# A change to a kernel

A Trainium2 kernel in Tile for eight cores. Each change is traced through the code before it is run; then its result is given, and at the end why.

## The inputs

From the reference program:

~~~python
D_MODEL = 1024
BATCH = 1
SEQ = 256
DEPTH = 2
CHUNK = 64
N_A = DEPTH // 2
N_B = DEPTH - N_A
N_DENSE = (DEPTH + 1) // 2
N_MOE = DEPTH // 2
GMLP_CHUNK = 128
A_FFN = 6 * D_MODEL
A_HALF = A_FFN // 2
A_GROUPS = 8
A_GROUP_DIM = A_HALF // A_GROUPS
B_HEAD_DIM = 64
B_HEADS = D_MODEL // B_HEAD_DIM
Q_BLOCK = 128
D_FF = ((8 * D_MODEL // 3 + 255) // 256) * 256
N_EXPERTS = 8
TOP_K = 2
D_EXPERT = 7 * D_MODEL // 2
RMS_EPS = 1e-6
NEG_INF = -1e30
kernel_name = "yoco_gmlp_fox_moe_trunk"
_drawn_inputs = setup_float32
def setup_float32(seed: int = 0) -> dict:
    key = jax.random.key(0)
    ks = jax.random.split(key, 24)
    def dense(k, shape, fan_in, s=1.0):
        return jax.random.normal(k, shape, jnp.float32) * (s * fan_in ** -0.5)
    def gain(k, shape):
        return 1.0 + 0.02 * jax.random.normal(k, shape, jnp.float32)
    return {
        "x": jax.random.normal(ks[0], (BATCH, SEQ, D_MODEL), jnp.float32),
        "a_norm_g": gain(ks[1], (N_A, D_MODEL)),
        "a_w_in": dense(ks[2], (N_A, D_MODEL, A_FFN), D_MODEL),
        "a_v_norm_g": gain(ks[3], (N_A, A_HALF)),
        "a_w_spatial": dense(ks[4], (N_A, A_GROUPS, GMLP_CHUNK, GMLP_CHUNK), GMLP_CHUNK, 0.5),
        "a_b_spatial": 1.0 + 0.1 * jax.random.normal(ks[5], (N_A, A_GROUPS, GMLP_CHUNK), jnp.float32),
        "a_w_out": dense(ks[6], (N_A, A_HALF, D_MODEL), A_HALF),
        "f_norm_g": gain(ks[7], (N_DENSE, D_MODEL)),
        "f_w_in": dense(ks[8], (N_DENSE, D_MODEL, 2 * D_FF), D_MODEL),
        "f_w_out": dense(ks[9], (N_DENSE, D_FF, D_MODEL), D_FF),
        "kv_norm_g": gain(ks[10], (D_MODEL,)),
        "kv_w": dense(ks[11], (D_MODEL, 2 * D_MODEL + B_HEADS), D_MODEL),
        "kv_b_f": 4.0 + 0.1 * jax.random.normal(ks[12], (B_HEADS,), jnp.float32),
        "k_norm_g": gain(ks[13], (B_HEAD_DIM,)),
        "b_norm_g": gain(ks[14], (N_B, D_MODEL)),
        "b_w_in": dense(ks[15], (N_B, D_MODEL, 2 * D_MODEL), D_MODEL),
        "q_norm_g": gain(ks[16], (N_B, B_HEAD_DIM)),
        "b_w_out": dense(ks[17], (N_B, D_MODEL, D_MODEL), D_MODEL),
        "m_norm_g": gain(ks[18], (N_MOE, D_MODEL)),
        "m_w_router": dense(ks[19], (N_MOE, D_MODEL, N_EXPERTS), D_MODEL),
        "m_w_in": dense(ks[20], (N_MOE, N_EXPERTS, D_MODEL, 2 * D_EXPERT), D_MODEL),
        "m_w_out": dense(ks[21], (N_MOE, N_EXPERTS, D_EXPERT, D_MODEL), D_EXPERT),
    }
def setup_float32(seed=0):
    import zlib
    import numpy as np
    out = dict(_drawn_inputs(seed))
    spreads = {}
    factors = {'a_v_norm_g': 3.438,
     'kv_norm_g': 8.0,
     'kv_b_f': 3.807,
     'k_norm_g': 5.066,
     'b_norm_g': 4.507,
     'q_norm_g': 8.0,
     'm_norm_g': 2.68}
    for name, (base, spread) in spreads.items():
        noise = np.random.default_rng([zlib.crc32(name.encode()), seed]).standard_normal(out[name].shape)
        drawn = base * np.exp(spread * noise) if base else spread * noise
        out[name] = __import__('jax').numpy.asarray(drawn.astype(out[name].dtype))
    for name, factor in factors.items():
        out[name] = (out[name] * factor).astype(out[name].dtype)
    return out
def setup_inputs():
    return {k: jnp.asarray(v).astype(jnp.bfloat16) for k, v in setup_float32(0).items()}
~~~

## The kernel

This version passes the check below. Parts that the changes do not touch are left out, as marked.

~~~python
import numpy as np
import concourse.bass as bass
from concourse import mybir
F32 = mybir.dt.float32
BF = mybir.dt.bfloat16
F16 = mybir.dt.float16
AF = mybir.ActivationFunctionType
OP = mybir.AluOpType
AX = mybir.AxisListType
GROUPS = [list(range(8))]
EPS = 1e-6
NEG = -1e30
CAP = 96
def input_shard_spec():
    e = ("core_a", "core_b", "hbm")
    return {
        "a_v_norm_g": (None, e),
        "a_w_spatial": (None, e, None, None),
        "a_b_spatial": (None, e, None),
        "a_w_out": (None, e, None),
        "f_norm_g": (None, e),
        "f_w_out": (None, e, None),
# ... lines 23 to 29 left out
def kernel(tc, ins, outs):
    nc = tc.nc
    V, S, G, PE, SP = nc.vector, nc.scalar, nc.gpsimd, nc.tensor, nc.sync
# ... lines 33 to 36 left out
    psum = es.enter_context(tc.psum_pool(name="psum", bufs=1))
    P0 = es.enter_context(tc.sbuf_pool(name="p0", bufs=1))
    PW = es.enter_context(tc.sbuf_pool(name="pw", bufs=1))
    def mm_ps(shape, dt=F32, tag="mm", bufs=4):
        return psum.tile(shape, dt, name="ps_" + tag, tag=tag, bufs=bufs)
    loads = []
    def load(dst, src, depth=3, q=None):
        i = (q or SP).dma_start(out=dst, in_=src)
        if depth is None:
            return i
        loads.append(i)
        if len(loads) > depth:
            tc.add_manual_dep(
                i.ins, loads[-1 - depth].ins.name,
                mybir.DependencyInfo(mybir.DependencyClass.Sync, mybir.DependencyReason.DATA),
                reason="bound the loads in flight",
            )
        return i
    def after(inst, anchor):
        tc.add_manual_dep(
            inst.ins, anchor.ins.name,
            mybir.DependencyInfo(mybir.DependencyClass.NoSync, mybir.DependencyReason.SCHED_ONLY),
            reason="order on the engine",
        )
        return inst
    ea = ExitStack()
    PK = ea.enter_context(tc.sbuf_pool(name="pk", bufs=1))
    eb = ExitStack()
    PA = eb.enter_context(tc.sbuf_pool(name="pa", bufs=1))
    S.preload_act_table_set("gelu_and_others")
    xtok = PA.tile([128, 2, 1024], BF, name="xtok", tag="snd1")
    x2 = ins["x"][0].rearrange("(c p) d -> p c d", p=128)
    wvs = [PW.tile([128, 4, 384], BF, name="wv%d" % i, tag="wi%s6" % "ab"[i]) for i in range(2)]
    wus = [PW.tile([128, 4, 384], BF, name="wu%d" % i, tag="wi%s7" % "ab"[i]) for i in range(2)]
    win = ins["a_w_in"][0].rearrange("(k p) n -> p k n", p=128)
    small = PA.tile([128, 8], BF, name="ga_bf")
    wsp = PA.tile([128, 128], BF, name="wsp")
    bsp = PA.tile([128, 128], BF, name="bsp")
    gvb = PA.tile([128, 3], BF, name="gvb")
    awo01 = PW.tile([128, 2, 1024], BF, name="awo01", tag="wod0")
    awo2 = PA.tile([128, 1, 1024], BF, name="awo2")
    awo = [awo01[:, 0, :], awo01[:, 1, :], awo2[:, 0, :]]
    awo_s = ins["a_w_out"][0].rearrange("(k p) n -> p k n", p=128)
    xown = PA.tile([128, 2, 128], BF, name="xown")
    gfb = PA.tile([128, 1], BF, name="gfb")
    gkv = PK.tile([128, 2, 8], BF, name="gkv")
    bfb = PK.tile([128, 2], BF, name="bfb")
    gkq = PK.tile([128, 2], BF, name="gkq")
    gmb = PK.tile([128, 1], BF, name="gmb")
    wrb = PK.tile([128, 8], BF, name="wrb")
    sel = P0.tile([128, 8], F32, name="sel")
# ... lines 88 to 99 left out
    for k in range(3):
        load(awo[k], awo_s[:, k, :])
    load(gfb[:], ins["f_norm_g"][0].unsqueeze(1), None)
    load(gkv[:, 0, :], ins["kv_norm_g"][:].rearrange("(k p) -> p k", p=128), None)
    load(gkv[:, 1, :], ins["b_norm_g"][0].rearrange("(k p) -> p k", p=128), None)
    kvraw = PA.tile([128, 8, 514], BF, name="kvraw")
# ... lines 106 to 112 left out
    fwi = PA.tile([128, 8, 704], BF, name="fwi")
# ... lines 114 to 122 left out
    fwo_t = PA.tile([128, 3, 1024], BF, name="fwo")
    fwo = [fwo_t[:, k, :] for k in range(3)]
    KF = [(0, 128), (128, 128), (256, 96)]
    for k, (o, n) in enumerate(KF):
        load(fwo_t[:n, k, :], ins["f_w_out"][0, o:o + n, :])
    load(gmb[:], ins["m_norm_g"][0].unsqueeze(1), None)
    load(wrb[:], ins["m_w_router"][0], None)
    load(sel[:], eye8[bass.ds(pid, 1), :].flatten().partition_broadcast(128), None)
    wo = PK.tile([128, 8, 128], BF, name="wo", tag="wo")
    load(wo[:], ins["b_w_out"][0].rearrange("(k p) n -> p k n", p=128))
    NJ = 14
    wia = [None] * NJ
    wib = [None] * NJ
    mwi = ins["m_w_in"][0, 0].rearrange("(k p) n -> p k n", p=128)
    mwo = ins["m_w_out"][0, 0].rearrange("(k p) n -> p k n", p=128)
    wod = [None] * NJ
    def load_in(j, pool):
        wia[j] = pool.tile([128, 8, 256], BF, name="wia%d" % j, tag="wia%d" % j)
        wib[j] = pool.tile([128, 8, 256], BF, name="wib%d" % j, tag="wib%d" % j)
        for k in (0, 4):
            load(wia[j][:, k:k + 4, :], mwi[:, k:k + 4, j * 256:j * 256 + 256])
            load(wib[j][:, k:k + 4, :], mwi[:, k:k + 4, 3584 + j * 256:3584 + j * 256 + 256])
    def load_out(j, pool, tag=None):
        wod[j] = pool.tile([128, 2, 1024], BF, name="wod%d" % j, tag=tag or "wod%d" % j)
        for k in range(2):
            load(wod[j][:, k, :], mwo[:, 2 * j + k, :])
    NE, NO1 = 8, 1
    for j in range(6):
        load_in(j, PW)
    E = mybir.EngineType
    es.enter_context(tc.manual_schedule(engines={E.PE, E.Activation, E.DVE, E.Pool}))
    nsel = P0.tile([2, 2, 128], F16, name="nsel")
    mh = P0.tile([128, 4], F32, name="mh")
    G.memset(mh[:], -0.5)
    idf = P0.tile([128, 128], F32, name="idf")
# ... lines 158 to 161 left out
    idb = P0.tile([128, 128], BF, name="idb")
    V.tensor_copy(idb[:], idf[:])
    idh = P0.tile([128, 128], F16, name="idh")
    V.tensor_copy(idh[:], idf[:])
    ones = P0.tile([128, 128], F32, name="ones")
    G.memset(ones[:], 1.0)
    tri = P0.tile([128, 128], F32, name="tri")
    G.memset(tri[:], 1.0)
    G.affine_select(out=tri[:], in_=tri[:], compare_op=OP.is_ge, fill=0.0, base=0, pattern=[[1, 128]], channel_multiplier=-1)
    stri = P0.tile([128, 128], F32, name="stri")
    G.memset(stri[:], 1.0)
    G.affine_select(out=stri[:], in_=stri[:], compare_op=OP.is_gt, fill=0.0, base=0, pattern=[[1, 128]], channel_multiplier=-1)
    cmask = P0.tile([128, 128], F32, name="cmask")
    G.memset(cmask[:], 0.0)
    G.affine_select(out=cmask[:], in_=cmask[:], compare_op=OP.is_ge, fill=NEG, base=0, pattern=[[-1, 128]], channel_multiplier=1)
    cmb = P0.tile([128, 128], BF, name="cmb")
    V.tensor_copy(cmb[:], cmask[:])
    iot = P0.tile([128, CAP], F32, name="iot")
    G.iota(iot[:], pattern=[[1, CAP]], base=0, channel_multiplier=0, allow_small_or_imprecise_dtypes=True)
    ga = PA.tile([128, 8], F32, name="ga")
    V.tensor_copy(ga[:], small[:])
    gv = PA.tile([128, 3], F32, name="gv")
    gf = PA.tile([128, 1], F32, name="gf")
    bB = PA.tile([128, 128], F32, name="bB")
    def rstd_of(ss, n, pool, nm):
        r = pool.tile([128, 1], F32, name=nm)
        V.tensor_scalar(r[:], ss, 1.0 / n, EPS, op0=OP.mult, op1=OP.add)
        G.tensor_tensor(r[:], r[:], mh[:, 0:1], op=OP.pow)
        return r
    def bcast_row(r, pool, nm):
        diag = pool.tile([128, 128], F32, name=nm + "_d", tag="diag")
        V.tensor_scalar(diag[:], idf[:], r[:], None, op0=OP.mult)
        ps = mm_ps([128, 128], tag="sm", bufs=2)
        PE.matmul(ps[:], lhsT=ones[:], rhs=diag[:], start=True, stop=True)
        R = pool.tile([128, 128], F32, name=nm, tag="R" + nm[-1])
        S.activation(R[:], ps[:], AF.Copy)
        return R
    class Block:
        def __init__(self, stream, outs):
            self.cm = tc.collective(replica_groups=GROUPS, shared_outs=outs, sems=len(outs), stream=stream)
            self.cc, self.outs, self.open = self.cm.__enter__(), outs, True
        def send(self, i, src, kind, pat):
            inc = self.cc.remote_dma_broadcast_einops(self.outs[i], src, remote_sem=self.cc.sems[i], **{kind: pat})
            self.cc.wait_inc(self.cc.sems[i], inc, acquire=[self.outs[i]])
            if self.open:
                self.cm.__exit__(None, None, None)
                self.open = False
    AG = "R p f -> S p R f"
    A2A = "R p S f -> S p R f"
    wT = PA.tile([128, 128], BF, name="wT")
    xhi = PK.tile([128, 8, 256], F16, name="xhi", tag="big0")
    xlo = PK.tile([128, 8, 256], F16, name="xlo", tag="big1")
    resid = PA.tile([128, 2, 128], F32, name="res0")
    rx = [None, None]
    def x_norm(c):
        scr = PA.tile([128, 1024], F32, name="scr", tag="snd0")
        ssx = PA.tile([128, 1], F32, name="ssx%d" % c)
        S.activation(scr[:], xtok[:, c, :], AF.Square, accum_out=ssx[:])
        rx[c] = rstd_of(ssx[:], 1024, PA, "rx%d" % c)
    def x_tr(c, q):
        sl = slice(c * 128, c * 128 + 128)
        pst = mm_ps([128, 4, 128], BF, tag="sm" if c else "tp", bufs=2)
        for i in range(4):
            k = q * 4 + i
            PE.transpose(pst[:, i, :], xtok[:, c, k * 128:k * 128 + 128], idb[:])
        for i in range(4):
            k = q * 4 + i
            S.activation(xhi[:, k, sl], pst[:, i, :], AF.Copy, scale=ga[:, k:k + 1])
        for i in range(4):
            k = q * 4 + i
            V.scalar_tensor_tensor(xlo[:, k, sl], pst[:, i, :], ga[:, k:k + 1], xhi[:, k, sl], op0=OP.mult, op1=OP.subtract)
    def own_and_w():
        pst = mm_ps([128, 3, 128], BF, tag="tp", bufs=2)
        PE.transpose(pst[:, 2, :], wsp[:], idb[:])
        for c in range(2):
            PE.transpose(pst[:, c, :], xown[:, c, :], idb[:])
        V.tensor_copy(resid[:], pst[:, 0:2, :])
        V.tensor_copy(wT[:], pst[:, 2, :])
        V.memset(wT[64:128, 0:64], 0.0)
    ssa = [PA.tile([128, 8, 1], F32, name="ssa%d" % c) for c in range(2)]
    vg, uu, pv, Rx = [None] * 2, [None] * 2, [None] * 2, [None] * 2
    def v_mm(c, ks):
        sl = slice(c * 128, c * 128 + 128)
        if ks[0] == 0:
            pv[c] = mm_ps([128, 384])
        for k in ks:
            PE.matmul(pv[c][:], lhsT=xhi[:, k, sl], rhs=wvs[k // 4][:, k % 4, :], start=(k == 0), stop=False)
            PE.matmul(pv[c][:], lhsT=xlo[:, k, sl], rhs=wvs[k // 4][:, k % 4, :], start=False, stop=(k == 7))
    def v_act(c):
        vg[c] = PA.tile([128, 384], F32, name="vg%d" % c, tag="vg%d" % c)
        S.activation(vg[c][:], pv[c][:], AF.Gelu, scale=rx[c][:])
        scr = PA.tile([128, 384], F32, name="scr2", tag="snd1")
        ssv = PA.tile([128, 1], F32, name="ssv%d" % c)
        V.scalar_tensor_tensor(scr[:], vg[c][:], 1.0, vg[c][:], op0=OP.mult, op1=OP.mult, accum_out=ssv[:])
        b1.send(c, ssv[:], "repeat", AG)
    def u_part(c, ms):
        sl = slice(c * 128, c * 128 + 128)
        if uu[c] is None:
            uu[c] = PA.tile([128, 3, 128], F32, name="uu%d" % c, tag="uu%d" % c)
        for m in ms:
            ps = mm_ps([128, 128])
            for k in range(8):
                PE.matmul(ps[:], lhsT=wus[k // 4][:, k % 4, m * 128:m * 128 + 128], rhs=xhi[:, k, sl], start=(k == 0), stop=False)
                PE.matmul(ps[:], lhsT=wus[k // 4][:, k % 4, m * 128:m * 128 + 128], rhs=xlo[:, k, sl], start=False, stop=(k == 7))
            up = PA.tile([128, 128], F32, name="up", tag="up", bufs=2)
            V.tensor_tensor(up[:], ps[:], Rx[c][:], op=OP.mult)
            S.activation(uu[c][:, m, :], up[:], AF.Gelu)
    snd = [None, None]
    rcv = [PA.tile([128, 8, 128], F32, name="rcv%d" % c) for c in range(2)]
    hTf = [PA.tile([128, 8, 129], F32, name="fT%d" % c) for c in range(2)]
    b1 = Block("b1", [ssa[0][:], ssa[1][:], rcv[0][:], rcv[1][:], hTf[0][:], hTf[1][:]])
    def out_partial(c, whi, wlo, wmat, kts, hook=None):
        n = len(kts)
        snd[c] = PA.tile([128, 8, 128], F32, name="snd%d" % c, tag="snd%d" % c)
        pss = [mm_ps([128, 2, 128]) for _ in range(4)]
        for ks in (range(n - 1), range(n - 1, n)):
            for hh in range(4):
                if hook is not None and ks[0] == n - 1 and hh in hook:
                    hook[hh]()
                for i in range(2):
                    d = hh * 2 + i
                    for k in ks:
                        kn = kts[k][1]
                        w = wmat[k][:kn, d * 128:d * 128 + 128]
                        PE.matmul(pss[hh][:, i, :], lhsT=w, rhs=whi[:kn, k, :], start=(k == 0 and i == 0), stop=False)
                        PE.matmul(pss[hh][:, i, :], lhsT=w, rhs=wlo[:kn, k, :], start=False, stop=(k == n - 1 and i == 1))
                if ks[0] == n - 1:
                    S.copy(snd[c][:, hh * 2:hh * 2 + 2, :], pss[hh][:])
    rv = [None, None]
    def v_norm(c, ssa):
        ssum = PA.tile([128, 1], F32, name="ssum%d" % c)
        V.tensor_reduce(ssum[:], ssa[:, :, 0], axis=AX.X, op=OP.add)
        rv[c] = rstd_of(ssum[:], 3072, PA, "rv%d" % c)
    def mid_v(c):
        vhi = PA.tile([128, 3, 128], F16, name="vhi%d" % c)
        vlo = PA.tile([128, 3, 128], F16, name="vlo%d" % c)
        ps = mm_ps([128, 3, 128])
        for m in range(3):
            vm = vg[c][:, m * 128:m * 128 + 128]
            S.activation(vhi[:, m, :], vm, AF.Copy, scale=rv[c][:])
            V.scalar_tensor_tensor(vlo[:, m, :], vm, rv[c][:], vhi[:, m, :], op0=OP.mult, op1=OP.subtract)
            PE.matmul(ps[:, m, :], lhsT=vhi[:, m, :], rhs=wT[:], start=True, stop=False)
            PE.matmul(ps[:, m, :], lhsT=vlo[:, m, :], rhs=wT[:], start=False, stop=True)
        return ps
    def mid_t(c, ps):
        thi = PA.tile([128, 3, 128], F16, name="thi%d" % c, tag="thi%d" % c)
        tlo = PA.tile([128, 3, 128], F16, name="tlo%d" % c, tag="tlo%d" % c)
        t2s = []
        for m in range(3):
            tt = PA.tile([128, 128], F32, name="tt", tag="tt", bufs=2)
            V.scalar_tensor_tensor(tt[:], ps[:, m, :], gv[:, m:m + 1], bB[:], op0=OP.mult, op1=OP.add)
            t2 = PA.tile([128, 128], F32, name="t2", tag="t2", bufs=3)
            V.tensor_tensor(t2[:], tt[:], uu[c][:, m, :], op=OP.mult)
            S.activation(thi[:, m, :], t2[:], AF.Copy)
            t2s.append(t2)
            if m:
                V.tensor_tensor(tlo[:, m - 1, :], t2s[m - 1][:], thi[:, m - 1, :], op=OP.subtract)
        V.tensor_tensor(tlo[:, 2, :], t2s[2][:], thi[:, 2, :], op=OP.subtract)
        return thi, tlo
    h = [[resid[:, c, :] for c in range(2)]]
    def send_partial(c, stage):
        blk, i = stage
        blk.send(i + c, snd[c][:], "rearrange", A2A)
    def reduce_scatter(c, nm, pool, lvl):
        red = PA.tile([128, 128], F32, name="red%d" % c)
        V.tensor_reduce(red[:], rcv[c][:].rearrange("p r t -> p t r"), axis=AX.X, op=OP.add)
        hn = pool.tile([128, 128], F32, name=nm + "%d" % c)
        V.tensor_tensor(hn[:], red[:], h[lvl][c], op=OP.add)
        if len(h) == lvl + 1:
            h.append([None, None])
        h[lvl + 1][c] = hn[:]
        return hn
    def share_a(c, hn, g, nm, pool):
        payf = pool.tile([128, 129], F32, name=nm + "p%d" % c)
        pay = payf[:].bitcast(F16)
        sq = pool.tile([128, 128], F32, name=nm + "q%d" % c)
        S.activation(sq[:], hn[:], AF.Square)
        if g is None:
            V.tensor_copy(pay[:, 0:128], hn[:])
            V.tensor_tensor(pay[:, 128:256], hn[:], pay[:, 0:128], op=OP.subtract)
        else:
            V.tensor_scalar(pay[:, 0:128], hn[:], g[:], None, op0=OP.mult)
            V.scalar_tensor_tensor(pay[:, 128:256], hn[:], g[:], pay[:, 0:128], op0=OP.mult, op1=OP.subtract)
        return payf, sq
    def share_b(c, payf, sq, nm, stage):
        ps = mm_ps([128, 1], tag="sm", bufs=2)
        PE.matmul(ps[:], lhsT=sq[:], rhs=ones[:, 0:1], start=True, stop=True)
        S.copy(payf[:, 128:129], ps[:])
        blk, i, dst = stage
        blk.send(i + c, payf[:], "repeat", AG)
        return dst[c][:].bitcast(F16), dst[c]
    def mean_sq(hT, pool, nm):
        ms = pool.tile([128, 1], F32, name=nm)
        V.tensor_reduce(ms[:], hT[:, :, 128], axis=AX.X, op=OP.add)
        return ms
    gkvf = PK.tile([128, 2, 8], F32, name="gkvf")
    gq = PK.tile([128, 1], F32, name="gq")
    gkqf = PK.tile([128, 2], F32, name="gkqf")
    bff = PK.tile([128, 2], F32, name="bff")
    gm = PK.tile([128, 1], F32, name="gm")
    wr = PK.tile([128, 8], F32, name="wr")
    w1 = PK.tile([128, 8, 514], F16, name="w1", tag="w1")
    w2 = PK.tile([128, 8, 258], F16, name="w2", tag="w2")
    def small_gains():
        V.tensor_copy(gkqf[:], gkq[:])
        V.scalar_tensor_tensor(gq[:], gkqf[:, 0:1], 0.125, gkqf[:, 1:2], op0=OP.mult, op1=OP.mult)
        V.tensor_copy(bff[:], bfb[:])
        V.tensor_copy(gm[:], gmb[:])
        V.tensor_copy(wr[:], wrb[:])
    def fold(ks):
        for k in ks:
            S.activation(w1[:, k, 0:258], kvraw[:, k, 0:258], AF.Copy, scale=gkvf[:, 0, k:k + 1])
            V.tensor_scalar(w1[:, k, 258:514], kvraw[:, k, 258:514], gkvf[:, 1, k:k + 1], None, op0=OP.mult)
            V.scalar_tensor_tensor(w2[:, k, 130:258], kvraw[:, k, 258:386], gkvf[:, 1, k:k + 1], w1[:, k, 258:386], op0=OP.mult, op1=OP.subtract)
            V.scalar_tensor_tensor(w2[:, k, 0:130], kvraw[:, k, 0:130], gkvf[:, 0, k:k + 1], w1[:, k, 0:130], op0=OP.mult, op1=OP.subtract)
    MF = [(0, 128), (128, 128), (256, 96)]
    fps = [[None] * 3, [None] * 3]
    Rf = [None, None]
    fhi, flo = [None, None], [None, None]
    rf = [None, None]
    def f_norm_a(c):
        rf[c] = rstd_of(mean_sq(hs[c], PA, "msf%d" % c)[:], 1024, PA, "rf%d" % c)
    def f_norm_b(c):
        Rf[c] = bcast_row(rf[c], PA, "Rf%d" % c)
    def f_mm(c, m, ys=(0, 1)):
        o, n = MF[m]
        if ys[0] == 0:
            fps[c][m] = mm_ps([128, 2, 128])
        for y in ys:
            for k in range(8):
                for z in range(2):
                    PE.matmul(fps[c][m][:n, y, :], lhsT=fwi[:, k, y * 352 + o:y * 352 + o + n], rhs=hT[c][:, k, z * 128:z * 128 + 128], start=(k == 0 and z == 0), stop=(k == 7 and z == 1))
    def f_gate(c, m, filler=None):
        o, n = MF[m]
        if m == 0:
            fhi[c] = PA.tile([128, 3, 128], F16, name="fhi%d" % c, tag="thi%d" % c)
            flo[c] = PA.tile([128, 3, 128], F16, name="flo%d" % c, tag="tlo%d" % c)
        ab = PA.tile([128, 2, 128], F32, name="fab", tag="vg%d" % (m % 2))
        V.tensor_tensor(ab[:n], fps[c][m][:n], Rf[c][:n].unsqueeze(1).to_broadcast([n, 2, 128]), op=OP.mult)
        sut = PA.tile([128, 3, 128], F32, name="sut", tag="uu%d" % (m % 2))
        s, u, t = sut[:, 0, :], sut[:, 1, :], sut[:, 2, :]
        S.activation(s[:n], ab[:n, 0, :], AF.Tanh, scale=0.5)
        V.scalar_tensor_tensor(u[:n], ab[:n, 0, :], 0.5, ab[:n, 1, :], op0=OP.mult, op1=OP.mult)
        V.scalar_tensor_tensor(t[:n], s[:n], 1.0, u[:n], op0=OP.add, op1=OP.mult)
        S.activation(fhi[c][:n, m, :], t[:n], AF.Copy)
        if filler is not None:
            filler()
        V.tensor_tensor(flo[c][:n, m, :], t[:n], fhi[c][:n, m, :], op=OP.subtract)
    KA = [(0, 128), (128, 128), (256, 128)]
    hT, hT2, hs, hs2 = [[None, None] for _ in range(4)]
    warm_n = [0]
    def warm(n):
        ps = mm_ps([128, 4, 128], tag="sm", bufs=2)
        for _ in range(n):
            PE.matmul(ps[:], lhsT=idb[:], rhs=idb[:].unsqueeze(1).to_broadcast([128, 4, 128]), start=True, stop=True)
    def finish_a(c, nm, pool, lvl, g, key):
        hn = reduce_scatter(c, nm, pool, lvl)
        return share_a(c, hn, g, key, pool)
    sh, pm = [None, None], [None, None]
    kTf, b2 = [], []
    def open_b2():
        kTf.extend(PK.tile([128, 8, 129], F32, name="kT%d" % c, tag="big%d" % c) for c in range(2))
        b2.append(Block("b2", [rcv[0][:], rcv[1][:], kTf[0][:], kTf[1][:]]))
    def set_pm(c):
        pm[c] = mid_v(c)
    def set_sh(c, *a):
        sh[c] = finish_a(c, *a)
    def set_hT(c):
        hT[c], hs[c] = share_b(c, sh[c][0], sh[c][1], "f", (b1, 4, hTf))
    def set_hT2(c):
        hT2[c], hs2[c] = share_b(c, sh[c][0], sh[c][1], "k", (b2[0], 2, kTf))
    x_tr(0, 0)
    x_norm(0)
    x_tr(0, 1)
    x_tr(1, 0)
    x_tr(1, 1)
    x_norm(1)
    v_mm(0, range(0, 8))
    v_mm(1, range(0, 8))
    Rx[0] = bcast_row(rx[0], PA, "Rx0")
    Rx[1] = bcast_row(rx[1], PA, "Rx1")
    v_act(0)
    u_part(0, [0])
    v_act(1)
    own_and_w()
    V.tensor_copy(gv[:], gvb[:])
    V.tensor_copy(bB[:], bsp[:])
    u_part(0, [1])
    u_part(0, [2])
    v_norm(0, ssa[0])
    set_pm(0)
    mt0 = mid_t(0, pm[0])
    u_part(1, [0])
    u_part(1, [1])
    v_norm(1, ssa[1])
    V.tensor_copy(gkvf[:], gkv[:])
    V.tensor_copy(gf[:], gfb[:])
    u_part(1, [2])
    out_partial(0, mt0[0], mt0[1], awo, KA, {1: lambda: set_pm(1)})
    send_partial(0, (b1, 2))
    mt1 = mid_t(1, pm[1])
    fold([0])
    out_partial(1, mt1[0], mt1[1], awo, KA, {0: lambda: set_sh(0, "h1", PA, 0, gf, "f"), 3: lambda: set_hT(0)})
    send_partial(1, (b1, 2))
    load_in(6, PW)
    load_in(7, PW)
    load_out(0, PW)
    warm(6)
    f_mm(0, 0)
    f_norm_a(0)
    set_sh(1, "h1", PA, 0, gf, "f")
    f_norm_b(0)
    f_mm(0, 1, (0,))
    set_hT(1)
    f_mm(0, 1, (1,))
    open_b2()
    f_gate(0, 0, lambda: fold([1]))
    small_gains()
    f_mm(0, 2)
    f_gate(0, 1, lambda: fold([2]))
    f_norm_a(1)
    fold([3])
    f_mm(1, 0)
    f_gate(0, 2)
    f_norm_b(1)
    out_partial(0, fhi[0], flo[0], fwo, KF)
    send_partial(0, (b2[0], 0))
    f_gate(1, 0, lambda: fold([4]))
    fold([5])
    f_mm(1, 1)
    f_mm(1, 2)
    f_gate(1, 1, lambda: fold([6]))
    f_gate(1, 2)
    S.preload_act_table_set("natural_log_exp_and_others")
    out_partial(1, fhi[1], flo[1], fwo, KF, {0: lambda: set_sh(0, "h2", PK, 1, None, "k"), 3: lambda: set_hT2(0)})
    send_partial(1, (b2[0], 0))
    fold([7])
    set_sh(1, "h2", PK, 1, None, "k")
    eb.close()
    el = ExitStack()
    PD = el.enter_context(tc.sbuf_pool(name="pd", bufs=1, reuse_waits="tile"))
    for j in range(NE, NJ):
        load_in(j, PD)
    NO = 8
    for j in range(NO1, NO):
        load_out(j, PD)
    kT = PK.tile([128, 256], F32, name="kT")
    qT = PK.tile([128, 256], F32, name="qT")
    cumh = PK.tile([2, 256], F16, name="cumh")
    cuml = PK.tile([2, 256], F16, name="cuml")
# ... lines 512 to 514 left out
    oT = [PK.tile([128, 8, 128], F16, name="oT%d" % c) for c in range(2)]
    xtf = [PK.tile([128, 8, 73], F32, name="xt%d" % c) for c in range(2)]
    xt = [t[:].bitcast(F16) for t in xtf]
    def b_r(c):
        msq = mean_sq(hs2[c], PK, "msq%d" % c)
        V.tensor_scalar(msq[:], msq[:], 1.0 / 1024, EPS, op0=OP.mult, op1=OP.add)
        r = PK.tile([128, 1], F32, name="rk%d" % c)
        G.tensor_tensor(r[:], msq[:], mh[:, 0:1], op=OP.pow)
        em = PK.tile([128, 1], F32, name="em%d" % c)
        V.tensor_scalar(em[:], msq[:], EPS, None, op0=OP.mult)
        nr = PK.tile([128, 1], F32, name="nr%d" % c)
        V.tensor_scalar(nr[:], r[:], -1.0, None, op0=OP.mult)
        st[c].update(r=r, em=em, nr=nr)
    def b_proj(c, hooks):
# ... lines 529 to 532 left out
        for k in range(8):
            if k in hooks:
                hooks[k]()
            hi, lo = hh[:, k, 0:128], hh[:, k, 128:256]
            PE.matmul(p1[:], lhsT=hi, rhs=w1[:, k, 0:258], start=(k == 0), stop=False)
            PE.matmul(p1[:, 0:130], lhsT=hi, rhs=w2[:, k, 0:130], start=False, stop=False)
            PE.matmul(p1[:, 0:130], lhsT=lo, rhs=w1[:, k, 0:130], start=False, stop=(k == 7))
        if 8 in hooks:
            hooks[8]()
        for k in range(8):
            hi, lo = hh[:, k, 0:128], hh[:, k, 128:256]
            PE.matmul(p2[:], lhsT=hi, rhs=w1[:, k, 258:514], start=(k == 0), stop=False)
            PE.matmul(p2[:, 0:128], lhsT=hi, rhs=w2[:, k, 130:258], start=False, stop=False)
            PE.matmul(p2[:, 0:128], lhsT=lo, rhs=w1[:, k, 258:386], start=False, stop=(k == 7))
    def b_norm(c):
        T0 = slice(c * 128, c * 128 + 128)
        p1, p2, r = st[c]["p1"], st[c]["p2"], st[c]["r"]
        ss = PK.tile([128, 4], F32, name="ss4", tag="ss4")
        scr = PK.tile([128, 4, 64], F32, name="scr", tag="scr3")
        f = PK.tile([128, 2], F32, name="fg", tag="fg")
        V.scalar_tensor_tensor(f[:], p1[:, 128:130], r[:], bff[:], op0=OP.mult, op1=OP.add)
        fa = PK.tile([128, 2], F32, name="fga", tag="fga")
# ... lines 555 to 559 left out
        xx = PK.tile([128, 4], F32, name="xx", tag="xx")
        V.tensor_scalar(xx[:], ss[:], 1.0 / 64, st[c]["em"][:], op0=OP.mult, op1=OP.add)
        y = PK.tile([128, 4], F32, name="y", tag="y")
# ... lines 563 to 566 left out
        t = PK.tile([128, 4], F32, name="t", tag="t")
# ... lines 568 to 571 left out
        for j, p in enumerate((p1, p2)):
            a = PK.tile([128, 128], F32, name="a%d" % j, tag="a%d" % j)
            V.tensor_tensor(a[:].rearrange("p (h d) -> p h d", h=2), p[:, 0:128].rearrange("p (h d) -> p h d", h=2), y[:, 2 * j:2 * j + 2].unsqueeze(2).to_broadcast([128, 2, 64]), op=OP.mult)
            st[c]["a"].append(a)
        nlf[c] = PK.tile([128, 2], F32, name="nlf%d" % c)
        V.scalar_tensor_tensor(nlf[c][:], f[:], 0.0, fa[:], op0=OP.min, op1=OP.subtract)
    def b_tr(c):
        T0 = slice(c * 128, c * 128 + 128)
        for a, dst in zip(st[c]["a"], (kT, qT)):
            pt = mm_ps([128, 128], tag="tp", bufs=2)
            PE.transpose(pt[:], a[:], idf[:])
            if dst is kT:
                S.copy(dst[:, T0], pt[:])
            else:
                V.tensor_scalar(dst[:, T0], pt[:], gq[:], None, op0=OP.mult)
        pc = mm_ps([2, 128], tag="sm", bufs=2)
        PE.matmul(pc[:], lhsT=nlf[c][:], rhs=tri[:], start=True, stop=(c == 0))
        if c == 1:
            PE.matmul(pc[:], lhsT=nlf[0][:], rhs=ones[:], start=False, stop=True)
        V.tensor_copy(cumh[:, T0], pc[:])
        V.tensor_tensor(cuml[:, T0], pc[:], cumh[:, T0], op=OP.subtract)
    def b_gate(c):
        vv[c] = PK.tile([128, 128], F16, name="vv%d" % c)
        S.activation(vv[c][:], st[c]["p1"][:, 130:258], AF.Copy, scale=st[c]["r"][:])
        sg = PK.tile([128, 128], F32, name="sg", tag="sg", bufs=2)
        S.activation(sg[:], st[c]["p2"][:, 128:256], AF.Exp, scale=st[c]["nr"][:])
        V.tensor_scalar(sg[:], sg[:], 1.0, None, op0=OP.add)
        V.reciprocal(sg[:], sg[:])
        st[c]["sg"] = sg
    def b_qk(c):
        T0 = slice(c * 128, c * 128 + 128)
        nk = (c + 1) * 128
        pls = [mm_ps([128, 256]) for i in range(2)]
        for i in range(2):
            PE.matmul(pls[i][:, 0:nk], lhsT=qT[i * 64:i * 64 + 64, T0], rhs=kT[i * 64:i * 64 + 64, 0:nk], start=True, stop=False)
            PE.matmul(pls[i][:, c * 128:nk], lhsT=idb[:], rhs=cmb[:], start=False, stop=False)
            PE.matmul(pls[i][:, 0:nk], lhsT=nsel[:, i, :], rhs=cumh[:, 0:nk], start=False, stop=False)
            PE.matmul(pls[i][:, 0:nk], lhsT=nsel[:, i, :], rhs=cuml[:, 0:nk], start=False, stop=True)
        st[c]["pls"] = pls
    def b_soft(c):
        nk, pls = (c + 1) * 128, st[c]["pls"]
        nm = PK.tile([128, 2], F32, name="nm", tag="nm")
        for i in range(2):
            V.tensor_reduce(nm[:, i:i + 1], pls[i][:, 0:nk], axis=AX.X, op=OP.max, negate=True)
        pr = PK.tile([128, 2, 256], F16, name="pr", tag="pr", bufs=2)
        sm = PK.tile([128, 2], F32, name="sm", tag="smx", bufs=2)
        for i in range(2):
            S.activation(pr[:, i, 0:nk], pls[i][:, 0:nk], AF.Exp, bias=nm[:, i:i + 1], accum_out=sm[:, i:i + 1])
        V.reciprocal(sm[:], sm[:])
        st[c].update(pr=pr, sm=sm)
    def b_pv(c):
        pr, sm, sg = st[c]["pr"], st[c]["sm"], st[c]["sg"]
        pT = PK.tile([128, 4, 128], F16, name="pT", tag="pT")
        pt = mm_ps([128, 4, 128], F16, tag="tp", bufs=2)
        po = mm_ps([128, 128], tag="sm", bufs=2)
        og = PK.tile([128, 128], F16, name="og", tag="og")
        for i in range(2):
            for b in range(c + 1):
                PE.transpose(pt[:, i * 2 + b, :], pr[:, i, b * 128:b * 128 + 128], idh[:])
            (S.copy if i else V.tensor_copy)(pT[:, i * 2:i * 2 + c + 1, :], pt[:, i * 2:i * 2 + c + 1, :])
        for i in range(2):
            for b in range(c + 1):
                PE.matmul(po[:, i * 64:i * 64 + 64], lhsT=pT[:, i * 2 + b, :], rhs=vv[b][:, i * 64:i * 64 + 64], start=(b == 0), stop=(b == c))
        for i in range(2):
            V.scalar_tensor_tensor(og[:, i * 64:i * 64 + 64], po[:, i * 64:i * 64 + 64], sm[:, i:i + 1], sg[:, i * 64:i * 64 + 64], op0=OP.mult, op1=OP.mult)
        pt = mm_ps([128, 128], F16, tag="tp", bufs=2)
        PE.transpose(pt[:], og[:], idh[:])
        pay = PK.tile([128, 128], F16, name="opay%d" % c)
        V.tensor_copy(pay[:], pt[:])
        b3[0].send(c, pay[:], "repeat", AG)
    h3t = P0.tile([128, 2, 128], F32, name="h3t")
    def B_out(c):
        ps = mm_ps([128, 128], tag="mm")
        for k in range(8):
            PE.matmul(ps[:], lhsT=wo[:, k, :], rhs=oT[c][:, k, :], start=(k == 0), stop=(k == 7))
        h3 = PK.tile([128, 128], F32, name="h3_%d" % c)
        V.tensor_tensor(h3[:], ps[:], h[2][c], op=OP.add)
        xg = PK.tile([128, 128], F32, name="xg%d" % c)
        S.activation(xg[:], h3[:], AF.Copy, scale=gm[:])
        sq = PK.tile([128, 128], F32, name="sq%d" % c)
        V.tensor_tensor(sq[:], h3[:], h3[:], op=OP.mult)
        pr = mm_ps([128, 16], tag="sm", bufs=2)
        PE.matmul(pr[:, 0:8], lhsT=xg[:], rhs=wr[:], start=True, stop=True)
        PE.matmul(pr[:, 8:9], lhsT=sq[:], rhs=ones[:, 0:1], start=True, stop=True)
        xpf = PK.tile([128, 73], F32, name="xp%d" % c)
        xp = xpf[:].bitcast(F16)
        V.tensor_copy(xpf[:, 64:73], pr[:, 0:9])
        pt = mm_ps([128, 128], tag="tp", bufs=2)
        PE.transpose(pt[:], xg[:], idf[:])
        S.copy(xp[:, 0:128], pt[:])
        b3[0].send(2 + c, xpf[:], "repeat", AG)
        pt = mm_ps([128, 128], tag="tp", bufs=2)
        PE.transpose(pt[:], h3[:], idf[:])
        V.tensor_copy(h3t[:, c, :], pt[:])
    def tr_qk(c):
        b_tr(c)
        b_qk(c)
    b_r(0)
    b_proj(0, {5: lambda: set_hT2(1)})
    b3.append(Block("b3", [oT[0][:], oT[1][:], xtf[0][:], xtf[1][:]]))
    b_norm(0)
    b_gate(0)
    b_r(1)
    b_proj(1, {8: lambda: tr_qk(0)})
    b_soft(0)
    b_norm(1)
    warm(6)
    b_tr(1)
    b_gate(1)
# ... lines 681 to 685 left out
    B_out(0)
    warm(6)
    B_out(1)
    warm(8)
    msk = P0.tile([128, 2, 8], F32, name="msk")
    gat = P0.tile([128, 2, 8], F32, name="gat")
    r3 = [None, None]
    for c in range(2):
        lg9 = PK.tile([128, 9], F32, name="lg9_%d" % c)
        V.tensor_reduce(lg9[:], xtf[c][:, :, 64:73].rearrange("p r e -> p e r"), axis=AX.X, op=OP.add)
        r3[c] = rstd_of(lg9[:, 8:9], 1024, P0, "r3_%d" % c)
        top = PK.tile([128, 8], F32, name="top%d" % c)
        V.max(top[:], lg9[:, 0:8])
        V.tensor_scalar(msk[:, c, :], lg9[:, 0:8], top[:, 1:2], None, op0=OP.is_ge)
        mid = PK.tile([128, 1], F32, name="mid%d" % c)
        V.tensor_tensor(mid[:], top[:, 0:1], top[:, 1:2], op=OP.add)
        dd = PK.tile([128, 8], F32, name="dd%d" % c)
# ... lines 703 to 706 left out
        V.tensor_tensor(gat[:, c, :], dd[:], msk[:, c, :], op=OP.mult)
    pp = mm_ps([128, 2, 8], tag="sm", bufs=2)
    PE.matmul(pp[:, 0, :], lhsT=stri[:], rhs=msk[:, 0, :], start=True, stop=True)
    PE.matmul(pp[:, 1, :], lhsT=stri[:], rhs=msk[:, 1, :], start=True, stop=False)
    PE.matmul(pp[:, 1, :], lhsT=ones[:], rhs=msk[:, 0, :], start=False, stop=True)
    pos = P0.tile([128, 2, 8], F32, name="pos")
    V.tensor_copy(pos[:], pp[:])
    px, own = [None, None], [None, None]
    for c in range(2):
        own[c] = own_p = P0.tile([128, 2], F32, name="ownp%d" % c)
        scr = PK.tile([128, 8], F32, name="scr4", tag="scr4")
        V.scalar_tensor_tensor(scr[:], pos[:, c, :], 1.0, sel[:], op0=OP.mult, op1=OP.mult, accum_out=own_p[:, 0:1])
        V.scalar_tensor_tensor(scr[:], msk[:, c, :], r3[c][:], sel[:], op0=OP.mult, op1=OP.mult, accum_out=own_p[:, 1:2])
        px[c] = P0.tile([128, CAP], F16, name="px%d" % c)
        V.tensor_scalar(px[c][:], iot[:], own_p[:, 0:1], own_p[:, 1:2], op0=OP.is_equal, op1=OP.mult)
    pc = mm_ps([128, 8], tag="sm", bufs=2)
    for c in range(2):
        PE.matmul(pc[:], lhsT=ones[:], rhs=msk[:, c, :], start=(c == 0), stop=(c == 1))
    cntf = P0.tile([1, 1], F32, name="cntf")
    V.tensor_reduce(cntf[:], pc[0:1, :], axis=AX.X, op=OP.max)
    cnt = P0.tile([1, 1], mybir.dt.int32, name="cnt")
    V.tensor_copy(cnt[:], cntf[:])
    xs = P0.tile([128, 8, CAP], BF, name="xs")
    for hh in range(2):
        ps = mm_ps([128, 4, CAP])
        for i in range(4):
            d = hh * 4 + i
            for c in range(2):
                PE.matmul(ps[:, i, :], lhsT=xt[c][:, d, 0:128], rhs=px[c][:], start=(c == 0), stop=(c == 1))
        (S.copy if hh else V.tensor_copy)(xs[:, hh * 4:hh * 4 + 4, :], ps[:])
    pgT = P0.tile([CAP, 8, 2, 128], F16, name="pgT")
    pgs = {}
    def combine_rows(e):
        pgs[e] = P0.tile([128, 2, CAP], F16, name="pg", tag="pg", bufs=2)
        for c in range(2):
            V.tensor_scalar(pgs[e][:, c, :], iot[:], pos[:, c, e:e + 1], gat[:, c, e:e + 1], op0=OP.is_equal, op1=OP.mult)
    def combine_matrix(e):
        pt = mm_ps([CAP, 2, 128], F16, tag="tp", bufs=2)
        for c in range(2):
            PE.transpose(pt[:, c, :], pgs[e][:, c, :], idh[:])
        S.copy(pgT[:, e, :, :], pt[:])
    py = [mm_ps([CAP, 512], tag="mm"), mm_ps([CAP, 512], tag="mm")]
    LATE = {8: (0, "wia0"), 9: (0, "wib0"), 10: (1, "wia1"), 11: (1, "wib1"), 12: (2, "wia2"), 13: (2, "wib2")}
    def up(j, e):
        ps = mm_ps([128, 2, CAP], tag="mm")
        for z, w in enumerate((wia[j], wib[j])):
            for k in range(8):
                PE.matmul(ps[:, z, :], lhsT=w[:, k, e * 128:e * 128 + 128], rhs=xs[:, k, :], start=(k == 0), stop=(k == 7))
        sl = P0.tile([128, CAP], F32, name="sl", tag="sl", bufs=2)
        S.activation(sl[:], ps[:, 0, :], AF.Silu)
        tb = P0.tile([128, CAP], BF, name="tb", tag="tb", bufs=3)
        V.tensor_tensor(tb[:], sl[:], ps[:, 1, :], op=OP.mult)
        return tb
    def down(j, e, tb):
        for n in range(2):
            PE.matmul(py[n][:], lhsT=tb[:], rhs=wod[j][:, e, n * 512:n * 512 + 512], start=(j == 0 and e == 0), stop=(j == NJ - 1 and e == 1))
    def slots_beyond(n):
        px2 = [PK.tile([128, CAP], F16, name="px2_%d" % c, tag="px2_%d" % c) for c in range(2)]
        for c in range(2):
            V.tensor_scalar(own[c][:, 0:1], own[c][:, 0:1], -float(CAP), None, op0=OP.add)
            V.tensor_scalar(pos[:, c, :], pos[:, c, :], -float(CAP), None, op0=OP.add)
            V.tensor_scalar(px2[c][:], iot[:], own[c][:, 0:1], own[c][:, 1:2], op0=OP.is_equal, op1=OP.mult)
        xs2 = PK.tile([128, 8, CAP], BF, name="xs2", tag="w2")
        for d in range(8):
            ps = mm_ps([128, CAP], tag="tp", bufs=2)
            for c in range(2):
                PE.matmul(ps[:], lhsT=xt[c][:, d, 0:128], rhs=px2[c][:], start=(c == 0), stop=(c == 1))
            V.tensor_copy(xs2[:, d, :], ps[:])
        py2 = [mm_ps([CAP, 512], tag="sm", bufs=2) for _ in range(2)]
        for s in range(28):
            o = s * 128
            wab = PK.tile([128, 2, 8, 128], BF, name="wab", tag="big%d" % (s % 2))
            wo2 = PK.tile([128, 1024], BF, name="wo2", tag=("wo", "w1")[s % 2])
            SP.dma_start(out=wab[:, 0], in_=mwi[:, :, o:o + 128])
            SP.dma_start(out=wab[:, 1], in_=mwi[:, :, 3584 + o:3584 + o + 128])
            SP.dma_start(out=wo2[:], in_=mwo[:, s, :])
            ps = mm_ps([128, 2, CAP], tag="tp", bufs=2)
            for z in range(2):
                for k in range(8):
                    PE.matmul(ps[:, z, :], lhsT=wab[:, z, k, :], rhs=xs2[:, k, :], start=(k == 0), stop=(k == 7))
            sl = PK.tile([128, CAP], F32, name="sl2", tag="a0")
            S.activation(sl[:], ps[:, 0, :], AF.Silu)
            tb = PK.tile([128, CAP], BF, name="tb2", tag="a1")
            V.tensor_tensor(tb[:], sl[:], ps[:, 1, :], op=OP.mult)
            for i in range(2):
                PE.matmul(py2[i][:], lhsT=tb[:], rhs=wo2[:, i * 512:i * 512 + 512], start=(s == 0), stop=(s == 27))
        yb2 = PK.tile([CAP, 1024], BF, name="yb2", tag="big0")
        for i in range(2):
            V.tensor_copy(yb2[:, i * 512:i * 512 + 512], py2[i][:])
        yr2 = PK.tile([CAP, 8, 128], BF, name="yr2", tag="big1")
        b5 = Block("b5", [yr2[:]])
        b5.send(0, yb2[:].rearrange("p (r d) -> p r d", r=8), "rearrange", A2A)
        po = mm_ps([128, 2, 128], tag="tp", bufs=2)
        for e in range(8):
            pg2 = PK.tile([128, 2, CAP], F16, name="pg2", tag="w2")
            pgt2 = PK.tile([CAP, 2, 128], F16, name="pgt2", tag="wo")
            pt = mm_ps([CAP, 2, 128], F16, tag="tp", bufs=2)
            for c in range(2):
                V.tensor_scalar(pg2[:, c, :], iot[:], pos[:, c, e:e + 1], gat[:, c, e:e + 1], op0=OP.is_equal, op1=OP.mult)
                PE.transpose(pt[:, c, :], pg2[:, c, :], idh[:])
            S.copy(pgt2[:], pt[:])
            for c in range(2):
                PE.matmul(po[:, c, :], lhsT=pgt2[:, c, :], rhs=yr2[:, e, :], start=(e == 0 and c == 0), stop=(e == 7 and c == 1))
        V.tensor_tensor(h3t[:], h3t[:], po[:], op=OP.add)
        if CAP * (n + 1) < 256:
            with tc.If(many > CAP * (n + 1)):
                slots_beyond(n + 1)
    yr = PW.tile([CAP, 8, 128], BF, name="yr", tag="wib3")
    oall = PW.tile([128, 2, 8, 128], BF, name="oall", tag="wia4")
    yb = PW.tile([CAP, 1024], BF, name="yb", tag="wia3")
    ob = P0.tile([128, 2, 128], BF, name="ob")
    prev = None
    def steps(j):
        nonlocal prev
        for e in range(2):
            tb = up(j, e)
            if prev is not None:
                down(*prev)
            prev = (j, e, tb)
        if 2 <= j < 10:
            combine_rows(j - 2)
        if 3 <= j < 11:
            combine_matrix(j - 3)
    JB = 11
    for j in range(JB):
        steps(j)
        for jj, (s_, tag) in LATE.items():
            if s_ == j - 1:
                load_out(jj, PW, tag)
        if j == 4:
            many = nc.values_load(cnt[:], min_val=0, max_val=256)
    down(*prev)
    def rest():
        nonlocal prev
        prev = None
        b4 = Block("b4", [yr[:], oall[:]])
        for j in range(JB, NJ):
            steps(j)
        down(*prev)
        S.copy(yb[:, 0:512], py[0][:])
        V.tensor_copy(yb[:, 512:1024], py[1][:])
        b4.send(0, yb[:].rearrange("p (r d) -> p r d", r=8), "rearrange", A2A)
        ps = mm_ps([128, 2, 128])
# ... lines 850 to 853 left out
        b4.send(1, ob[:], "repeat", "R p c d -> S p c R d")
    with tc.If(many > CAP, preferred_fallthrough_block=False) as cmp:
        slots_beyond(1)
        rest()
# ... lines 858 to 860 left out
    for c in range(2):
        (SP if c else nc.scalar).dma_start(out=o2[:, c, :], in_=oall[:, c].rearrange("p r d -> p (r d)"))
    el.close()
    ea.close()
    es.close()
~~~

## The check

Each version is built for the chip and then run in the instruction-level simulator with its race detector on. The run must end, and the outputs must be finite and agree with the reference within bounds. A version can fail by a data race, a semaphore race, a deadlock, NaN or inf, wrong values, a read of memory that it has not written, or a refusal by the build. The simulator fills memory that was never written with NaN and refuses most reads of bytes that still belong to an earlier tile. Tile gives a tile its slot at its first write; tiles of one tag take their slots in the order in which the code first writes them, while other ready work may be reordered; a deadlock over slots is found when the kernel is built. The race detector takes semaphore waits and drains, with what follows from them, as order. Queue order serves between TensorE's matmuls and transposes, except in the row-tile case below; on another engine it does not order a compute instruction's write after an earlier compute instruction's read, whatever the distance. It also counts as data races, when nothing orders them, two engines on one PSUM bank and 32-partition quadrant, reads included; two matmuls from different row tiles of one tiling mode into one bank and quadrant; and two Pool instructions in which different Q7 cores both read or both write the same 16 partitions, the cores being counted from each operand's start partition. A wait on an engine's compute instruction covers its earlier compute instructions. Most reads of SBUF or PSUM bytes last written under another tensor's name are refused, padding included.

## Change 1, to the kernel above

~~~diff
--- before.py
+++ after.py
@@ -218,12 +218,15 @@
         ssx = PA.tile([128, 1], F32, name="ssx%d" % c)
         S.activation(scr[:], xtok[:, c, :], AF.Square, accum_out=ssx[:])
         rx[c] = rstd_of(ssx[:], 1024, PA, "rx%d" % c)
+    xps = {}
     def x_tr(c, q):
-        sl = slice(c * 128, c * 128 + 128)
-        pst = mm_ps([128, 4, 128], BF, tag="sm" if c else "tp", bufs=2)
+        pst = xps[c, q] = mm_ps([128, 4, 128], BF, tag="sm" if c else "tp", bufs=2)
         for i in range(4):
             k = q * 4 + i
             PE.transpose(pst[:, i, :], xtok[:, c, k * 128:k * 128 + 128], idb[:])
+    def x_cp(c, q):
+        sl = slice(c * 128, c * 128 + 128)
+        pst = xps[c, q]
         for i in range(4):
             k = q * 4 + i
             S.activation(xhi[:, k, sl], pst[:, i, :], AF.Copy, scale=ga[:, k:k + 1])
@@ -346,7 +349,7 @@
     def share_b(c, payf, sq, nm, stage):
         ps = mm_ps([128, 1], tag="sm", bufs=2)
         PE.matmul(ps[:], lhsT=sq[:], rhs=ones[:, 0:1], start=True, stop=True)
-        S.copy(payf[:, 128:129], ps[:])
+        V.tensor_copy(payf[:, 128:129], ps[:])
         blk, i, dst = stage
         blk.send(i + c, payf[:], "repeat", AG)
         return dst[c][:].bitcast(F16), dst[c]
@@ -430,72 +433,80 @@
         hT[c], hs[c] = share_b(c, sh[c][0], sh[c][1], "f", (b1, 4, hTf))
     def set_hT2(c):
         hT2[c], hs2[c] = share_b(c, sh[c][0], sh[c][1], "k", (b2[0], 2, kTf))
+    x_norm(0)
     x_tr(0, 0)
-    x_norm(0)
     x_tr(0, 1)
+    x_cp(0, 0)
+    x_cp(0, 1)
+    x_norm(1)
     x_tr(1, 0)
     x_tr(1, 1)
-    x_norm(1)
+    x_cp(1, 0)
     v_mm(0, range(0, 8))
+    v_act(0)
+    x_cp(1, 1)
     v_mm(1, range(0, 8))
+    v_act(1)
     Rx[0] = bcast_row(rx[0], PA, "Rx0")
+    u_part(0, [0])
     Rx[1] = bcast_row(rx[1], PA, "Rx1")
-    v_act(0)
-    u_part(0, [0])
-    v_act(1)
+    u_part(0, [1])
+    u_part(0, [2])
     own_and_w()
     V.tensor_copy(gv[:], gvb[:])
     V.tensor_copy(bB[:], bsp[:])
-    u_part(0, [1])
-    u_part(0, [2])
     v_norm(0, ssa[0])
+    u_part(1, [0])
     set_pm(0)
+    u_part(1, [1])
     mt0 = mid_t(0, pm[0])
-    u_part(1, [0])
-    u_part(1, [1])
+    u_part(1, [2])
     v_norm(1, ssa[1])
     V.tensor_copy(gkvf[:], gkv[:])
     V.tensor_copy(gf[:], gfb[:])
-    u_part(1, [2])
-    out_partial(0, mt0[0], mt0[1], awo, KA, {1: lambda: set_pm(1)})
+    set_pm(1)
+    out_partial(0, mt0[0], mt0[1], awo, KA)
     send_partial(0, (b1, 2))
     mt1 = mid_t(1, pm[1])
-    fold([0])
-    out_partial(1, mt1[0], mt1[1], awo, KA, {0: lambda: set_sh(0, "h1", PA, 0, gf, "f"), 3: lambda: set_hT(0)})
+    out_partial(1, mt1[0], mt1[1], awo, KA, {0: lambda: set_sh(0, "h1", PA, 0, gf, "f"), 2: lambda: set_hT(0)})
     send_partial(1, (b1, 2))
     load_in(6, PW)
     load_in(7, PW)
     load_out(0, PW)
-    warm(6)
+    warm(4)
+    fold([0, 1])
     f_mm(0, 0)
     f_norm_a(0)
+    f_mm(0, 1, (0,))
+    f_norm_b(0)
+    fold([2])
     set_sh(1, "h1", PA, 0, gf, "f")
-    f_norm_b(0)
-    f_mm(0, 1, (0,))
+    f_mm(0, 1, (1,))
     set_hT(1)
-    f_mm(0, 1, (1,))
     open_b2()
-    f_gate(0, 0, lambda: fold([1]))
+    f_gate(0, 0)
+    f_mm(0, 2)
+    f_gate(0, 1)
     small_gains()
-    f_mm(0, 2)
-    f_gate(0, 1, lambda: fold([2]))
-    f_norm_a(1)
-    fold([3])
-    f_mm(1, 0)
     f_gate(0, 2)
-    f_norm_b(1)
     out_partial(0, fhi[0], flo[0], fwo, KF)
     send_partial(0, (b2[0], 0))
-    f_gate(1, 0, lambda: fold([4]))
+    f_norm_a(1)
+    f_mm(1, 0)
+    f_norm_b(1)
+    fold([3, 4])
+    f_mm(1, 1)
+    f_gate(1, 0)
     fold([5])
-    f_mm(1, 1)
+    f_gate(1, 1)
+    set_sh(0, "h2", PK, 1, None, "k")
     f_mm(1, 2)
-    f_gate(1, 1, lambda: fold([6]))
+    set_hT2(0)
     f_gate(1, 2)
+    out_partial(1, fhi[1], flo[1], fwo, KF)
+    send_partial(1, (b2[0], 0))
     S.preload_act_table_set("natural_log_exp_and_others")
-    out_partial(1, fhi[1], flo[1], fwo, KF, {0: lambda: set_sh(0, "h2", PK, 1, None, "k"), 3: lambda: set_hT2(0)})
-    send_partial(1, (b2[0], 0))
-    fold([7])
+    fold([6, 7])
     set_sh(1, "h2", PK, 1, None, "k")
     eb.close()
     el = ExitStack()
@@ -746,6 +757,8 @@
             PE.transpose(pt[:, c, :], pgs[e][:, c, :], idh[:])
         S.copy(pgT[:, e, :, :], pt[:])
     py = [mm_ps([CAP, 512], tag="mm"), mm_ps([CAP, 512], tag="mm")]
+    yT = [mm_ps([128, 4, CAP], tag="sm", bufs=2) for _ in range(2)]
+    JT = 11
     LATE = {8: (0, "wia0"), 9: (0, "wib0"), 10: (1, "wia1"), 11: (1, "wib1"), 12: (2, "wia2"), 13: (2, "wib2")}
     def up(j, e):
         ps = mm_ps([128, 2, CAP], tag="mm")
@@ -758,8 +771,20 @@
         V.tensor_tensor(tb[:], sl[:], ps[:, 1, :], op=OP.mult)
         return tb
     def down(j, e, tb):
+        if j < JT:
+            for d in range(8):
+                PE.matmul(yT[d // 4][:, d % 4, :], lhsT=wod[j][:, e, d * 128:d * 128 + 128], rhs=tb[:], start=(j == 0 and e == 0 and d % 4 == 0), stop=(j == JT - 1 and e == 1 and d % 4 == 3))
+            return
         for n in range(2):
-            PE.matmul(py[n][:], lhsT=tb[:], rhs=wod[j][:, e, n * 512:n * 512 + 512], start=(j == 0 and e == 0), stop=(j == NJ - 1 and e == 1))
+            PE.matmul(py[n][:], lhsT=tb[:], rhs=wod[j][:, e, n * 512:n * 512 + 512], start=False, stop=(j == NJ - 1 and e == 1))
+    def turn():
+        yTh = PK.tile([128, 8, CAP], F16, name="yTh", tag="w2")
+        (V.tensor_copy)(yTh[:, 0:4, :], yT[0][:])
+        S.copy(yTh[:, 4:8, :], yT[1][:])
+        return yTh
+    def turn_mm(yTh):
+        for d in range(8):
+            PE.matmul(py[d // 4][:, d % 4 * 128:d % 4 * 128 + 128], lhsT=yTh[:, d, :], rhs=idh[:], start=(d % 4 == 0), stop=False)
     def slots_beyond(n):
         px2 = [PK.tile([128, CAP], F16, name="px2_%d" % c, tag="px2_%d" % c) for c in range(2)]
         for c in range(2):
@@ -815,19 +840,23 @@
     oall = PW.tile([128, 2, 8, 128], BF, name="oall", tag="wia4")
     yb = PW.tile([CAP, 1024], BF, name="yb", tag="wia3")
     ob = P0.tile([128, 2, 128], BF, name="ob")
-    prev = None
+    prev = yTh = None
     def steps(j):
-        nonlocal prev
+        nonlocal prev, yTh
         for e in range(2):
             tb = up(j, e)
             if prev is not None:
+                if prev[:2] == (JT, 0):
+                    turn_mm(yTh)
                 down(*prev)
+                if prev[:2] == (JT - 1, 1):
+                    yTh = turn()
             prev = (j, e, tb)
         if 2 <= j < 10:
             combine_rows(j - 2)
         if 3 <= j < 11:
             combine_matrix(j - 3)
-    JB = 11
+    JB = 12
     for j in range(JB):
         steps(j)
         for jj, (s_, tag) in LATE.items():
~~~

### Trace

1. The diff, in order.
 - `x_tr` is split: transposes stay in it, copies move to `x_cp`, joined by `xps` (tags `tp`, `sm`).
 - `share_b`: the `payf[:, 128:129]` copy moves from `S` to `V`.
 - The driver list is reordered: `x_norm`, `v_mm`/`v_act`, `u_part`, `fold`, `f_mm`/`f_gate`, `set_sh`. `set_pm(1)` leaves the hook at `hh == 1` of `out_partial(0, ...)` and runs before it. `set_hT(0)` moves from hook 3 to 2. The hooks of the second `out_partial(1, ...)` become plain calls (tag `sm`).
 - New `yT`, two `sm` tiles [128,4,96] F32, and `JT = 11`. `down` writes `yT` for j < 11 and `py` after that. `turn`/`turn_mm` use `yTh` (tag `w2`).
 - `steps` calls them; `JB` goes from 11 to 12.

2. Does the split of `x_tr` overfill a tag? `x_tr(0,0)` and `x_tr(0,1)` take the two `tp` slots and both are copied out before another `tp` tile. `x_tr(1,0)` and `x_tr(1,1)` take the two `sm` slots; `x_cp(1,0)` and `x_cp(1,1)` read them before `bcast_row` asks for `sm`. The line `x_cp(1, 1)` ahead of `Rx[0] = bcast_row(...)` closes it.

3. `v_act(0)` writes `scr2` under tag `snd1`, the slot of `xtok`. Is `xtok` still needed? Its last readers, `x_norm(1)`, `x_tr(1, 0)` and `x_tr(1, 1)`, all stand before `v_act(0)`. `v_mm(0)` reads chunk 0 of `xhi`/`xlo`, filled by `x_cp(0,*)`; `v_mm(1)` comes after `x_cp(1,1)`. This closes.

4. `u_part(0,[0])` needs `Rx[0]`, written one line earlier; `u_part(1,[0])` needs `Rx[1]`, also written. `set_pm(0)` needs `wT`, filled in `own_and_w`, and `rv[0]` from `v_norm(0)`. `mid_t(0)` needs `uu[0]`, `gv` and `bB`, all earlier. Through here the `mm` tag has `pm[0]` plus one `u_part` tile open at a time, against 4 slots.

5. Next, `set_pm(1)` followed by `out_partial(0, ...)`. `mid_v` makes `ps = mm_ps([128, 3, 128])`, one of 4 `mm` slots, and its matmuls write it at once. `pm[1]` is read only in `mid_t(1, pm[1])`, which comes after `out_partial(0)` and `send_partial(0, ...)`.
 `out_partial` makes `pss = [mm_ps([128, 2, 128]) for _ in range(4)]`. With n = 3, the first `ks` is `range(2)`: it writes hh = 0, 1, 2, 3 with no copy between. Copies (`if ks[0] == n - 1`) come only in the second trip. So hh = 0, 1, 2 fill the other three slots and the first write of `pss[3]` needs a fifth tile's slot.

6. Question: can a slot come free anyway? `pss[0]` is freed by the `S.copy` at hh = 0 of the second trip, which needs k = 2 matmuls that stand after `pss[3]`'s first write on TensorE. That route is shut. The remaining route is `pm[1]`, through `mid_t(1)`.

7. An overlap of five is not a fault by itself. The version before the change has `f_mm(1, 0)` open across `out_partial(0, fhi[0], ...)`, also 1 + 4 tiles. There the sole reader is the first `V.tensor_tensor(ab[:n], fps[c][m][:n], ...)` of `f_gate(1, 0)`, which waits for no copy of that `out_partial`, so VectorE frees the slot. The test is whether `mid_t(1)` can likewise finish reading without ScalarE.

8. `mid_t(1)` on VectorE, by hand.
 - m = 0: `tt` reads `ps[:, 0, :]`, then `t2`; ScalarE is given `S.activation(thi[:, 0, :], t2[:], ...)`.
 - m = 1: `tt` reads `ps[:, 1, :]`, then `t2`, then `V.tensor_tensor(tlo[:, m - 1, :], t2s[m - 1][:], thi[:, m - 1, :], ...)`, which reads `thi[:, 0, :]` and waits for ScalarE.
 - m = 2: only now `tt` reads `ps[:, 2, :]`, the last read of `pm[1]`.
 A tile is released after all its accessors, so `pm[1]` stays held until m = 2.

9. Where does ScalarE stand? Its `thi[:, 0, :]` activation is issued after the four `S.copy(snd[c]...)` of `out_partial(0)`. The line `es.enter_context(tc.manual_schedule(engines={E.PE, E.Activation, E.DVE, E.Pool}))` names all three engines involved, so code order is taken as the queue order; the Trainium skill's page on PSUM states that the ScalarE and VectorE queues are strict FIFO. The ring is:
 - TensorE: first write of `pss[3]` waits for the slot of `pm[1]`;
 - VectorE: the m = 2 read of `pm[1]` stands behind `tlo[:, 0, :]`, which waits for `thi[:, 0, :]`;
 - ScalarE: that activation stands behind `S.copy` of `pss[0]`;
 - that copy waits for TensorE matmuls behind the first write of `pss[3]`.
 The ring closes without depending on timing. In the old code the hook `{1: lambda: set_pm(1)}` asked for the slot after the hh = 0 copy had been emitted, so `pss[0]` could give it up. Reordering of ScalarE would break the ring; the `manual_schedule` line is what argues against it.

10. The remaining driver places. Later, `f_mm(1,0)` now follows `out_partial(0, fhi...)`, and `f_gate(1, 2)` precedes the last `out_partial`, so those sets have four slots. The order of `b2` sends stays 0, 2, 1, 3. `share_b` on `V` reads a PSUM column and writes F32 in SBUF, which is legal.

11. `yT`: 4 * 96 * 4 = 1536 bytes, one bank each. Only d % 4 == 0 at j = 0, e = 0 has `start`; the skill's PSUM page says that clears the bits of the whole bank in the written quadrants, so d % 4 = 1 to 3 overwrite and later trips add. M is 128, so all quadrants agree. This closes.

12. Turn: `steps(11)`, e = 0, runs `down(10,1)` and `turn()`; e = 1 runs `turn_mm`, then `down(11,0)`. `down(11,1)` comes after the loop, and `rest` does j = 12, 13. `turn_mm` starts each `py` bank at d = 0 and 4 and fills all 512 columns. `yTh` needs 1536 bytes in `w2`'s 4128. `py2` takes `sm` only after `turn` has read `yT`. No fault here.

13. Weighing: the tail change holds by its flags. The one finding is the `mm` slot ring at `set_pm(1)` before `out_partial(0)`, five tiles on four slots with the last read of `pm[1]` behind ScalarE work that is itself behind the blocked matmuls. It is met first, in the build's slot allocation. The expected outcome is a deadlock; the doubt left is how strictly `manual_schedule` holds code order.

Verdict before the run: it deadlocks (chance of passing: 12 in 100).

### Result

The version deadlocked.

~~~text
concourse.bass_interp.DeadlockException: Deadlock detected!
Tile ps_mm_589 (needed by I-614, InstMatmult from kernel.py::289) is waiting for a slot of tag 'mm' of pool 'psum' (bufs=4); all of that tag's slots are held by ps_mm_572, ps_mm_586, ps_mm_587, ps_mm_588.
Tile wod0_749 (needed by I-750, InstDMACopy from kernel.py::44) is waiting for a slot of tag 'wod0' (without tag= or offset=, a tile's tag is its name) of pool 'pw' (bufs=1); all of that tag's slots are held by awo01_121.
If the tiles on a line above must be live at the same time, raise bufs= for their tag or give some of them another tag.
Core 0, ins I-615, InstMatmult from kernel.py::290 deadlocked waiting for instruction I-614, InstMatmult from kernel.py::289 to start in instruction I-615
Core 0, ins I-616, InstMatmult from kernel.py::289 deadlocked waiting for instruction I-615, InstMatmult from kernel.py::290 to start in instruction I-616
Core 0, ins I-617, InstMatmult from kernel.py::290 deadlocked waiting for instruction I-616, InstMatmult from kernel.py::289 to start in instruction I-617
Core 0, ins I-618, InstMatmult from kernel.py::289 deadlocked waiting for instruction I-617, InstMatmult from kernel.py::290 to start in instruction I-618
Core 0, ins I-619, InstMatmult from kernel.py::290 deadlocked waiting for instruction I-617, InstMatmult from kernel.py::290 to start in instruction I-619
Core 0, ins I-621, InstMatmult from kernel.py::290 deadlocked waiting for instruction I-617, InstMatmult from kernel.py::290 to start in instruction I-621
Core 0, ins I-621, InstMatmult from kernel.py::290 deadlocked waiting for instruction I-620, InstMatmult from kernels/tile_own_2
~~~

## Trying a fix

Steps 5 to 9 found this ring. In the first line, `ps_mm_589` is `pss[3]`, `ps_mm_572` is `pm[1]`, and 586 to 588 are `pss[0]` to `pss[2]`. `wod0_749` waits behind it for `awo01_121`. `pm[1]` must first be written after the copy of `pss[0]`.

~~~diff
--- before.py
+++ after.py
@@ -465,6 +465,5 @@
     V.tensor_copy(gkvf[:], gkv[:])
     V.tensor_copy(gf[:], gfb[:])
-    set_pm(1)
-    out_partial(0, mt0[0], mt0[1], awo, KA)
+    out_partial(0, mt0[0], mt0[1], awo, KA, {1: lambda: set_pm(1)})
     send_partial(0, (b1, 2))
     mt1 = mid_t(1, pm[1])
~~~

At hook 1 the copy of `pss[0]` is already queued and needs only earlier matmuls, so `pm[1]` can take that slot. The live `mm` tiles stay at four, and `mid_t(1)` remains after the last copy. The patch adds no tile. The risk lies in what the build had not reached: the reordered sends, the `yT` and `py` accumulation, and the `w2` reuse. Their slots and flags count out correctly, so a pass is likely. Chance of passing: 85 in 100.

The patched version passed the check.

The run confirms that the ring is gone and that the rest of the change passes the check; the patched version was not run on a chip. The patch cures the fault. It gives up the early place of `set_pm(1)`. "`pm[1]` must first be written after the copy" is too strong: by the code, `mid_t(1, pm[1])` moved ahead of `out_partial(0, ...)` would also break the ring, though no run tested it.

## Why change 1 failed

The deciding rule comes from the code and the message: a tile whose tag has all its slots held waits for one of them to be released, and a ring forms when every release stands, in the in-order engine queues, behind that wait. Before the change, the hook at `hh == 1` placed the first write of `pm[1]` behind the copy that releases `pss[0]`, and that copy needed only matmuls already issued. The `wod0` line is a consequence: `awo01` is still to be read by these `out_partial` calls.

On a chip. The build stops while the instructions are being ordered, so no program exists and nothing reaches a chip.

The trace in hindsight. The verdict was right, and for the real cause; steps 5 to 9 decided it. The numbers recounted hold: `yT` is 4 * 96 * 4 = 1536 bytes, `yTh` 8 * 96 * 2 = 1536, and `w2` 8 * 258 * 2 = 4128. The result settles the doubt left in steps 9 and 13: no reordering of ScalarE opened the ring. Steps 11 and 12 are borne out by the patched version, which keeps the tail and passes. The trace named no second fault, and none showed. The last send in `rest` rests partly on left-out lines, but nothing in the verdict does.

To carry over. When a tile's first write is moved ahead of a block that opens every slot of its tag before freeing one, follow the tile's last reader through each in-order engine queue and see whether it stands behind anything that waits for that block's blocked writes, such as the block's own copies.
